# A change to a kernel

A Trainium2 kernel in Tile. Each change is traced through the code before it is run; then its result is given, and at the end why.

## The inputs

From the reference program:

~~~python
D_MODEL = 1024
BATCH = 1
SEQ = 256
DEPTH = 1
D_MIX = D_MODEL
RWKV_WIDTH = D_MIX // 2
RWKV_HEAD_DIM = 64
RWKV_HEADS = RWKV_WIDTH // RWKV_HEAD_DIM
DECAY_LORA = 64
ICLR_LORA = 64
GATE_LORA = 128
GLA_V_WIDTH = D_MIX - RWKV_WIDTH
GLA_HEADS = 4
GLA_DV = GLA_V_WIDTH // GLA_HEADS
GLA_DK = GLA_DV // 2
GLA_K_WIDTH = GLA_HEADS * GLA_DK
GLA_GATE_LORA = 16
GLA_TAU = 16.0
GLA_CHUNK = 16
N_GROUPS = 4
EXPERTS_PER_GROUP = 8
N_EXPERTS = N_GROUPS * EXPERTS_PER_GROUP
TOP_K = 2
D_EXPERT = 512
MOE_BLOCK = 128
RMS_EPS = 1e-6
RWKV_GN_EPS = 64e-5
RWKV_SPLITS = (RWKV_WIDTH, RWKV_WIDTH, RWKV_WIDTH, DECAY_LORA, DECAY_LORA, ICLR_LORA, ICLR_LORA, GATE_LORA)
GLA_SPLITS = (GLA_K_WIDTH, GLA_K_WIDTH, GLA_V_WIDTH, GLA_GATE_LORA, GLA_GATE_LORA, GLA_V_WIDTH)
RWKV_COLS = sum(RWKV_SPLITS)
D_IN_PROJ = RWKV_COLS + sum(GLA_SPLITS)
DEPTH_2 = 2
N_EVEN = (DEPTH_2 + 1) // 2
N_ODD = DEPTH_2 // 2
Q_BLOCK = 128
EPS = 1e-6
SB_HEADS = 8
SB_HEAD_DIM = 64
MLA_HEADS = 8
def setup_inputs(seed=0):
    out = dict(first_inputs(seed))
    for name, value in second_inputs(seed + 1).items():
        if name != "x":
            out[name + "_2"] = value
    return out
def setup_inputs(seed=0):
    import zlib
    import numpy as np
    out = dict(_drawn_inputs(seed))
    spreads = {}
    factors = {'rw_ln_b': 4.122,
     'moe_b_coarse': 3.5,
     'moe_b_fine': 3.016,
     'att_q_latent_norm_2': 5.425,
     'att_kv_latent_norm_2': 3.754,
     'att_q_norm_2': 3.385,
     'att_k_norm_2': 4.162,
     'ssm_norm_2': 42.958,
     'ssm_a_re_2': 200.0,
     'dffn_norm_2': 5.68,
     'moe_norm_2': 4.348,
     'ssm_a_im_2': 2.9,
     'ssm_log_dt_2': 2.913,
     'ssm_b_re_2': 2.863,
     'ssm_b_im_2': 3.255,
     'ssm_c_re_2': 2.995,
     'ssm_c_im_2': 2.827}
    for name, (base, spread) in spreads.items():
        noise = np.random.default_rng([zlib.crc32(name.encode()), seed]).standard_normal(out[name].shape)
        drawn = base * np.exp(spread * noise) if base else spread * noise
        out[name] = jnp.asarray(drawn.astype(out[name].dtype))
    for name, factor in factors.items():
        out[name] = (out[name] * factor).astype(out[name].dtype)
    return out
~~~

## The kernel

This version passes the check below. Parts that the changes do not touch are left out, as marked.

~~~python
import math
from contextlib import ExitStack
import concourse.bass as bass
import concourse.tile as tile
from concourse import _compat
from concourse import mybir
from concourse.masks import make_identity
def _quiet(msg, *args, **kwargs):
    pass
_compat.warn_once_per_call_stack = _quiet
try:
    _compat.log.warn_once_per_call_stack = _quiet
# ... lines 13 to 19 left out
OP = mybir.AluOpType
AX = mybir.AxisListType
PSUM = bass.MemoryType.PSUM
T = 256
D = 1024
RMS_EPS = 1e-6
def bc(ap, axis, n):
    a = ap.unsqueeze(axis)
    s = list(a.shape)
    s[axis] = n
    return a.to_broadcast(s)
class Kern:
# ... lines 32 to 42 left out
    def ps(self):
        return self.pp.tile([128, 512], F32, name=self.name("ps"), tag="ps")
# ... lines 45 to 59 left out
    def ahead(self, engine=None):
# ... lines 61 to 78 left out
                    hi, lo = e["parts"] = tuple(self.split_pool.tile([128, 4, 512], F32R, name=self.name(n), tag=n, bufs=self.n_split) for n in ("wh", "wl"))
# ... lines 80 to 87 left out
    def split(self, hi, lo, src, engine=None):
# ... lines 89 to 115 left out
    def by_feature(self, hT, cols, ps=None, ahead=True):
        ps = ps or [self.ps() for _ in range((len(cols) + 1) // 2)]
# ... lines 118 to 127 left out
    def by_token(self, hT, n=512):
        ps = [self.ps(), self.ps()]
# ... lines 130 to 143 left out
        self.i2 = c.tile([128, 64], F32, name="i2")
# ... lines 145 to 178 left out
        nc.gpsimd.affine_select(out=v, in_=v, pattern=[[-b, nb], [0, b]], compare_op=OP.is_ge, fill=0.0, base=0, channel_multiplier=1)
        nc.gpsimd.affine_select(out=v, in_=v, pattern=[[b, nb], [0, b]], compare_op=OP.is_ge, fill=0.0, base=b - 1, channel_multiplier=-1)
    def tri(self, out, in_, kind):
        sgn = 1 if kind[0] == "l" else -1
        self.nc.gpsimd.affine_select(out=out, in_=in_, pattern=[[sgn, in_.shape[1]]], compare_op=OP.is_gt if kind[1] == "t" else OP.is_ge,
                                     fill=0.0, base=0, channel_multiplier=-sgn)
# ... lines 185 to 190 left out
        junk = pool.tile([128, D], F32, name=self.name("junk"), tag=tag or "junk", bufs=2 if tag else 1)
# ... lines 192 to 195 left out
    def norm_T(self, pool, wvec, tag=None, between=None):
        nc = self.nc
        both = pool.tile([128, 2, 8, T], F32R, name=self.name("hT"), tag="hT", bufs=1)
        hT = [both[:, i] for i in range(2)]
        with ExitStack() as es:
            tmp = pool if tag else es.enter_context(self.tc.tile_pool(name=self.name("norm"), bufs=1, reuse_waits="tile"))
            xn = tmp.tile([128, 2, D], F32, name=self.name("xn"), tag=tag or "xn", bufs=1)
            for b in range(2):
                r = self.rstd(tmp, self.x[:, b, :], D)
                nc.vector.tensor_scalar(xn[:, b, :], self.x[:, b, :], r, None, OP.mult)
            if between:
                between()
            self.transpose_in(xn, wvec, hT)
        return hT
    def transpose_in(self, xn, wvec, parts=None, whole=None):
# ... lines 211 to 255 left out
CH = 64
NCH = 4
# ... lines 258 to 265 left out
def pe(t):
    return "pe", t, 0.15
def dve(n, k=1):
    return "dve", k * (66 + n) / 960, 0.13
def act(n, k=1):
    return "act", k * (130 + n) / 1200, 0.15
def pool(n, k=1):
    return "pool", k * (0.12 + n * 0.0022), 0.1
# ... lines 274 to 312 left out
class Mixer:
    def __init__(self, K, moe):
        self.K, self.moe = K, moe
    def masks(self, pool, tmp_pool):
        K, nc = self.K, self.K.nc
# ... lines 318 to 336 left out
        tmp = mk("mtmp", [128, 128], tmp_pool)
# ... lines 338 to 366 left out
        for c0 in (1920, 2432, 2976, 512, 0, 1024):
# ... lines 368 to 372 left out
    def run(self, more):
        K, tc = self.K, self.K.tc
        with tc.tile_pool(name="mix", bufs=1) as self.mid, tc.tile_pool(name="mix2", bufs=1) as self.late:
            with tc.tile_pool(name="front", bufs=1) as self.front:
                for nm in ("sig0", "sig1", "av0", "av1"):
                    self.cm(self.late, nm)
                K.slots(self.late, 1, 0, 4, "krk")
                K.constants(self.front)
                K.begin(0, self.front, 2)
                self.start()
                schedule(self.gla(), self.inputs())
            with tc.tile_pool(name="rec", bufs=1, reuse_waits="tile") as self.sb:
                more()
                K.begin(1)
                self.rwkv()
# ... lines 388 to 390 left out
        K, nc, a, mid, front = self.K, self.K.nc, self.K.a, self.mid, self.front
        V = K.vec
# ... lines 393 to 396 left out
        self.hT = K.norm_T(front, V["ln1_w"], "tok", between)
        K.go(1)
        self.w2, self.gz = front.tile([128, 2, 512], F32, name="w2"), front.tile([128, 2, 512], F32, name="gz")
        for i, nm in enumerate(("rw_w2", "rw_a2")):
# ... lines 401 to 426 left out
        ps = yield from self.K.by_feature(self.hT, cols)
# ... lines 428 to 430 left out
        ps = yield from self.K.by_token(self.hT)
# ... lines 432 to 434 left out
        K, nc, front = self.K, self.K.nc, self.front
# ... lines 436 to 449 left out
        K, nc, a, mid, front, V = self.K, self.K.nc, self.K.a, self.mid, self.front, self.K.vec
# ... lines 451 to 474 left out
        both = front.tile([128, 2, 2, 512], F32, name="tok", tag="tok")
# ... lines 476 to 504 left out
        for hp in range(2):
# ... lines 506 to 530 left out
        for hp in range(2):
# ... lines 532 to 539 left out
        K, nc, gp, V = self.K, self.K.nc, self.front, self.K.vec
        def need(x):
            return until(lambda: x in self.ready)
        def tile(name, shape=(128, 2, NCH, CH), pool=gp, tag=None, bufs=1):
            return pool.tile(list(shape), F32, name=K.name(name), tag=tag or name, bufs=bufs)
        def fl(t):
            return t.rearrange("p n c t -> p (n c t)")
# ... lines 547 to 569 left out
        qi, kb, qh, at = (tile(n, blk, self.late, t) for n, t in (("gqi", "sig0"), ("gkb", "sig1"), ("gqh", "av0"), ("gat", "av1")))
# ... lines 571 to 655 left out
    def tt(self, name, shape, bufs=1, tag=None):
        return self.sb.tile(shape, F32, name=self.K.name(name), tag=tag or name, bufs=bufs)
# ... lines 658 to 661 left out
        nc, sb = self.K.nc, self.sb
# ... lines 663 to 675 left out
        self.s0 = [sb.tile([128, 4, 2, CH], F32, name=f"s0{d}") for d in range(2)]
# ... lines 677 to 733 left out
        K, nc = self.K, self.K.nc
# ... lines 735 to 745 left out
        K, nc, V = self.K, self.K.nc, self.K.vec
# ... lines 747 to 761 left out
        for hp in range(2):
# ... lines 763 to 771 left out
        K, nc, V, mid = self.K, self.K.nc, self.K.vec, self.late
        c = (i, NCH - 1 - i)[d]
        def tile(name):
            return mid.tile([128, 4, CH], F32, name=K.name(name), tag=f"{name}{d}", bufs=1)
        def fl(t):
            t = t.rearrange("p n t -> p (n t)")
            return t[:, ::-1] if d else t
        cum, pex, pin, pinv, bb, kd = (tile(n) for n in ("cum", "pex", "pin", "pinv", "bb", "kd"))
# ... lines 780 to 815 left out
        K, nc = self.K, self.K.nc
# ... lines 817 to 821 left out
        def fl(t):
            return t.rearrange("p b t -> p (b t)")
# ... lines 824 to 879 left out
        K, nc = self.K, self.K.nc
# ... lines 881 to 890 left out
        def mm(lhs, rhs, out, add=None):
# ... lines 892 to 914 left out
        K, nc = self.K, self.K.nc
        i, c, ar, w1, w2, tt_ = s["i"], s["c"], s["ar"], s["w1"], s["w2"], s["tt"]
        s0 = self.s0[d]
# ... lines 918 to 970 left out
        K, nc, V = self.K, self.K.nc, self.K.vec
# ... lines 972 to 980 left out
        nc.tensor.matmul(p, K.bd64, y, start=True, stop=True)
# ... lines 982 to 987 left out
        nc.tensor.matmul(p, K.bd64, sq, start=True, stop=True)
# ... lines 989 to 1000 left out
        K, nc = self.K, self.K.nc
# ... lines 1002 to 1014 left out
        K, nc = self.K, self.K.nc
# ... lines 1016 to 1036 left out
        K, moe = self.K, self.moe
        yield from until(lambda: ("x", 0) in self.over and ("x", 1) in self.over and min(self.done["advanced"]) == NCH)
        xT = [self.mid.tile([128, D], F32, name=K.name("xT"), tag=("gate", "glaT")[b], bufs=1).rearrange("p (k t) -> p k t", k=8) if b else None for b in range(2)]
        junk = self.mid.tile([128, 2, D], F32, name="junk", tag="vbd", bufs=1)
# ... lines 1041 to 1053 left out
        for _ in range(6):
            next(last)
        for _ in lockstep(first, last):
# ... lines 1057 to 1068 left out
    nc.gpsimd.iota(t, pattern=[[-1, 8]], base=8, channel_multiplier=0, allow_small_or_imprecise_dtypes=True)
    nc.gpsimd.tensor_scalar(t, t, 1.0 / 16, None, OP.mult)
class Moe1:
# ... lines 1072 to 1075 left out
        def load(nm, e, rows, r0, n, c0=0, cols=512):
# ... lines 1077 to 1090 left out
    def __init__(self, K, sb=None):
        self.K, self.sb = K, sb
    def load_router(self):
        K, nc, a = self.K, self.K.nc, self.K.a
        P = 128
# ... lines 1096 to 1101 left out
        for nm, o, n in (("moe_b_coarse", 0, 4), ("moe_b_fine", 4, 32)):
# ... lines 1103 to 1106 left out
        self.m, self.ohg, self.f8, self.best, self.two = (
            K.const.tile([P, 2, n], F32, name=f"rt_{nm}") for nm, n in (("m", 1), ("g", 4), ("f8", 8), ("best", 8), ("two", 8)))
    def square(self, b, junk):
        K, r = self.K, self.rs[:, b:b + 1]
        K.nc.scalar.activation(junk, K.x[:, b, :], AF.Square, accum_out=r)
    def rstd(self, b):
        K, r = self.K, self.rs[:, b:b + 1]
        K.nc.scalar.activation(r, r, AF.Identity, bias=K.eps, scale=1.0 / D)
        K.nc.gpsimd.tensor_tensor(r, r, K.m_half, OP.pow)
    def turn(self, b, h, xT):
        K, nc = self.K, self.K.nc
# ... lines 1118 to 1136 left out
        co, fi, m, ohg = lg[:, 0:4], lg[:, 4:36].rearrange("p (g e) -> p g e", g=4), self.m[:, b], self.ohg[:, b]
        cand, top, own = tmp[:, 0:4], tmp[:, 4:5], tmp[:, 8:40].rearrange("p (g e) -> p g e", g=4)
        nc.vector.tensor_reduce(m, co, axis=AX.X, op=OP.max)
# ... lines 1140 to 1153 left out
    def t(self, name, shape, bufs=1, dt=F32, tag=None):
        tag = tag or name
        pool = self.sb2 if tag == "ghid" else self.sb
        return pool.tile(shape, dt, name=self.K.name(name), tag=tag, bufs=bufs)
    def route(self):
        K, nc, a, sb = self.K, self.K.nc, self.K.a, self.sb
        P = 128
        self.slot = self.t("slot", [P, self.CAP])
        nc.gpsimd.iota(self.slot, pattern=[[1, self.CAP]], base=1, channel_multiplier=0, allow_small_or_imprecise_dtypes=True)
        ones = self.t("ones", [P, P])
        nc.gpsimd.memset(ones, 1.0)
        before = self.t("before", [P, P])
# ... lines 1166 to 1182 left out
        def weights():
            co, f8, m, m1, e1 = lg[:, :, 0:4], self.f8, self.m, self.best[:, :, 0:1], self.two
# ... lines 1185 to 1211 left out
    def general(self):
        K, nc, tc, a = self.K, self.K.nc, self.K.tc, self.K.a
        idx, cnt = self.t("idx", [128, 32]), self.t("cnt", [128, 1])
        nc.gpsimd.iota(idx, pattern=[[1, 32]], base=0, channel_multiplier=0, allow_small_or_imprecise_dtypes=True)
# ... lines 1216 to 1223 left out
        with tc.If(self.n_over > 0):
            for b in range(2):
                hT = self.t("g_hT", [128, 8, 128], tag="xg")
# ... lines 1227 to 1241 left out
        K, pend = self.K, None
# ... lines 1243 to 1260 left out
        K, nc = self.K, self.K.nc
        P = 128
# ... lines 1263 to 1278 left out
        K, nc = self.K, self.K.nc
        P, g, oh = 128, s["g"], s["oh"]
# ... lines 1281 to 1290 left out
    def expert_group(self, s, beside, last):
# ... lines 1292 to 1325 left out
        hT = self.t("hidT", [P, 4, P], tag="ghid")
# ... lines 1327 to 1375 left out
class Phase:
    def __init__(self, K, sb):
        self.K, self.sb = K, sb
    def t(self, name, shape, bufs=1, dt=F32, tag=None):
        return self.sb.tile(shape, dt, name=self.K.name(name), tag=tag or name, bufs=bufs)
def out_loads(K, src, n_k):
    return [(K.w_load(src, k0, c0, 512), True) for c0 in (0, 512) for k0 in range(0, n_k, 4)]
def out_add(K, lhs, n_k):
    nc = K.nc
    for h in range(2):
        p = [K.ps() for _ in range(2)]
# ... lines 1387 to 1397 left out
def rope_table():
# ... lines 1399 to 1401 left out
    return np.concatenate([np.cos(ang), np.sin(ang)], axis=1).astype(np.float32)
class Attention(Phase):
    COLS = ((0, 512), (512, 512), (1024, 512), (1536, 416))
    @classmethod
# ... lines 1406 to 1419 stand in the diff
        for dst, src in ((lnf, row_bcast(a, "ln_f_w", D)), (self.rope, a["rope"].rearrange("(b p) f -> p b f", p=P)),
                         (self.wq, a["att_w_q_up_2"][0].rearrange("(c p) f -> p c f", p=P)), (self.wkv, a["att_w_kv_up_2"][0]),
                         (self.gq, row_bcast(a, "att_q_norm_2", 96)), (self.gk, row_bcast(a, "att_k_norm_2", 96))):
            nc.sync.dma_start(dst, src)
            yield
        ones = self.ones = t("ones", [P, P])
        nc.gpsimd.memset(ones, 1.0)
        self.after = t("after", [P, P])
        K.tri(self.after, ones, "ge")
        self.neg_s, self.neg_c = t("neg_s", [P, P]), t("neg_c", [P, 2, P])
        for m, kind in ((self.neg_s, "lt"), (self.neg_c[:, 1], "ge")):
            K.tri(m, ones, kind)
            nc.vector.tensor_scalar(m, m, 1.0, 1e30, OP.subtract, OP.mult)
        nc.gpsimd.memset(self.neg_c[:, 0], 0.0)
    def front(self, i):
        K, nc = self.K, self.K.nc
        h = slice(i * 512, (i + 1) * 512)
        for w in range(2):
            for b in range(2):
                if w:
                    nc.vector.tensor_tensor(K.x[:, b, h], K.x[:, b, h], self.lnf[:, h], OP.mult)
                nc.scalar.activation(K.ps(), K.x[:, b, h], AF.Square, accum_out=self.ss[:, w, b, i:i + 1])
    def run(self):
        K, nc, V = self.K, self.K.nc, self.K.vec
        P = 128
        ss, r = self.ss, self.r
        nc.vector.tensor_tensor(r, ss[:, :, :, 0], ss[:, :, :, 1], OP.add)
        r1, r2, q = r[:, 0], r[:, 1], self.q
        nc.vector.tensor_scalar(r1, r1, 1.0 / D, RMS_EPS, OP.mult, OP.add)
        nc.vector.reciprocal(q, r1)
        nc.vector.tensor_tensor(r2, r2, q, OP.mult)
        nc.vector.tensor_scalar(r2, r2, 1.0 / D, RMS_EPS, OP.mult, OP.add)
        nc.gpsimd.tensor_tensor(r, r, K.m_half.unsqueeze(2).to_broadcast([P, 2, 2]), OP.pow)
        nc.vector.tensor_tensor(r2, r2, r1, OP.mult)
        xn = self.t("xn", [P, 2, D], tag="kT")
        for b in range(2):
            nc.vector.tensor_scalar(xn[:, b], K.x[:, b], r2[:, b:b + 1], None, OP.mult)
        K.go()
        self.hT = [self.t(f"hT{i}", [P, 8, T], dt=F32R) for i in range(2)]
        K.transpose_in(xn, V["att_norm_2"], self.hT)
        for b in range(2):
            nc.gpsimd.tensor_scalar(K.x[:, b], K.x[:, b], r1[:, b:b + 1], None, OP.mult)
        self.kz, self.qT, self.kT = self.t("kz", [P, 4, 2, T]), self.t("qT", [P, 8, T]), self.t("kT", [P, 8, T])
        nc.gpsimd.memset(self.kz, 0.0)
        nc.gpsimd.memset(self.qT[96:128], 0.0)
        nc.gpsimd.memset(self.kT[96:128], 0.0)
        self.ready = set()
        sticks, softs = iter(range(4)), iter(range(4))
        schedule(self.latents(), self.expand(0), self.expand(1), *(self.softs(softs) for _ in range(2)), *(self.sticks(sticks) for _ in range(3)),
                 self.inputs(), self.output())
    def need(self, *xs):
        return until(lambda: all(x in self.ready for x in xs))
    def inputs(self):
        K, nc, V = self.K, self.K.nc, self.K.vec
# ... lines 1474 to 1481 left out
        for i in range(2):
            ps = yield from K.by_feature(self.hT, [0, 128, 256, 384])
            for hp in range(2):
                pv = ps[hp].rearrange("p (n t) -> p n t", n=2)
# ... lines 1486 to 1500 left out
    def latents(self):
        K, nc, V = self.K, self.K.nc, self.K.vec
# ... lines 1503 to 1506 left out
        parts = ((0, 256), (256, 128))
        yield act(384, 2)
        junk = self.t("qj", [P, 8, 96], 2, tag="lb").rearrange("p h d -> p (h d)")
# ... lines 1510 to 1530 left out
    def expand(self, b):
# ... lines 1532 to 1534 left out
        gq, gk, wq, wkv, rope, lat, latT, vm = self.gq, self.gk, self.wq, self.wkv, self.rope, self.lat, self.latT, self.vm
        def rope_apply(dst, src, b, n):
            cos, sin = (bc(rope[:, b, i * 16:i * 16 + 16], 1, n) for i in range(2))
            t1, t2 = (self.t(nm, [P, 8, 16], 2) for nm in ("rt1", "rt2"))
# ... lines 1539 to 1545 left out
        qn, junk = self.t("qn", [P, 8, 96], 2, tag="la"), self.t("qj", [P, 8, 96], 2, tag="lb")
# ... lines 1547 to 1572 left out
        for i in range(2):
# ... lines 1574 to 1576 left out
            pv = p.rearrange("p (h d) -> p h d", h=4)
# ... lines 1578 to 1580 left out
        junk = self.t("qj", [P, 8, 96], 2, tag="lb")
# ... lines 1582 to 1623 left out
    def stick(self, pr):
# ... lines 1625 to 1627 left out
        z, sp = self.t("sz", [P, 2, 384], 3), self.t("ssp", [P, 2, 384], 3)
# ... lines 1629 to 1667 left out
    def softmax(self, pr):
# ... lines 1669 to 1706 left out
        for h in range(2):
            q, hd = slice(h * 64, h * 64 + 64), 2 * pr + h
# ... lines 1709 to 1712 left out
def ffn_loads(K, experts):
    out = []
    steps = [(w, f) for w in experts for f in range(7)]
    for s in range(len(steps) + 1):
        if s < len(steps):
            (wg, wu, _), f = steps[s]
            out += [(w, k0, f * 512, 512) for w in (wg, wu) for k0 in (0, 4)]
        if s:
            (_, _, wd), f = steps[s - 1]
            out += [(wd, 4 * f, c0, 512) for c0 in (0, 512)]
    return [(K.w_load(*z), True) for z in out]
class DenseFfn(Phase):
    NF = 7
# ... lines 1726 to 1732 stand in the diff
        y = [K.ps() for _ in range(4)]
        def down(f, hid):
            for i in range(2):
                wd = K.take()[0]
                for b in range(2):
                    for j in range(4):
                        K.mm3(y[2 * b + i], [z[:, j, b * 128:(b + 1) * 128] for z in hid], [z[:, j, :] for z in wd], f == 0 and j == 0, f == self.NF - 1 and j == 3)
                if f == self.NF - 1:
                    for b in range(2):
                        o = K.x[:, b, i * 512:(i + 1) * 512]
                        nc.vector.tensor_tensor(o, o, y[2 * b + i], OP.add)
                K.done(ahead=(f < self.NF - 1 or i == 0))
        before = None
        for f in range(self.NF):
            hid = [self.t(f"hid{i}", [128, 4, T], 2, F32R) for i in range(2)]
            cols = [0, 128, 256, 384]
            pg, pu = drive(K.by_feature(hT, cols)), drive(K.by_feature(hT, cols))
            for hp in range(2):
                s = self.t("silu", [128, 512], 2)
                nc.scalar.activation(s, pg[hp], AF.Silu)
# ... lines 1753 to 1764 stand in the diff
            [(K.w_load(K.a["ssm_w_glu_2"][0], 0, c0, 512), True) for c0 in (1024, 0, 1536, 512)]
    def prepare(self, open_keep):
        K, nc, a = self.K, self.K.nc, self.K.a
        P, N = 128, self.NT
        keep = self.keep = open_keep()
        with K.tc.tile_pool(name="s5prep", bufs=1, reuse_waits="tile", side="right") as tp:
            def t(nm, shape, tag=None):
                return tp.tile(shape, F32, name=K.name("p_" + nm), tag=tag or nm, bufs=1)
            st = t("st", [N, 3, P])
            for i, nm in enumerate(("ssm_a_re_2", "ssm_a_im_2")):
                nc.sync.dma_start(st[:, i, :], bass.AP(tensor=a[nm].tensor, offset=a[nm].offset, ap=[[P, N], [1, P]]))
            ld = t("ld", [N, 2])
            nc.sync.dma_start(ld, bass.AP(tensor=a["ssm_log_dt_2"].tensor, offset=a["ssm_log_dt_2"].offset, ap=[[2, N], [1, 2]]))
            bre, bim = t("bre", [P, N, 16]), t("bim", [P, N, 16])
            for o, nm in ((bre, "ssm_b_re_2"), (bim, "ssm_b_im_2")):
                nc.sync.dma_start(o, bass.AP(tensor=a[nm].tensor, offset=a[nm].offset, ap=[[16, P], [16 * P, N], [1, 16]]))
# ... lines 1781 to 1783 left out
            for _ in range(18):
# ... lines 1785 to 1787 left out
            for i in range(3):
                nc.tensor.transpose(p[:, i * N:(i + 1) * N], st[:, i, :], K.ident[0:N, 0:N])
            prm = t("prm", [P, 3, N])
            nc.vector.tensor_copy(prm.rearrange("p i n -> p (i n)"), p[:, 0:3 * N])
            are, aim, dt = prm[:, 0], prm[:, 1], prm[:, 2]
            def tt(o, x, y, op):
                nc.vector.tensor_tensor(o, x, y, op)
            def cmul(o, x, y, tmp):
                tt(o[0], x[0], y[0], OP.mult)
                yield
                tt(tmp, x[1], y[1], OP.mult)
                yield
                tt(o[0], o[0], tmp, OP.subtract)
                yield
                tt(o[1], x[0], y[1], OP.mult)
                yield
                tt(tmp, x[1], y[0], OP.mult)
                yield
                tt(o[1], o[1], tmp, OP.add)
                yield
# ... lines 1808 to 1811 left out
            mag, th = t("mag", [P, N]), t("th", [P, N])
# ... lines 1813 to 1817 left out
            tt(th, aim, dt, OP.mult)
            def reduce(x, tmp):
                nc.vector.tensor_scalar(tmp, x, 1.0 / (2 * math.pi), 12582912.0, OP.mult, OP.add)
                nc.vector.tensor_scalar(tmp, tmp, -12582912.0, None, OP.add)
                for c in (6.28125, 2 * math.pi - 6.28125):
                    nc.vector.scalar_tensor_tensor(x, tmp, -c, x, OP.mult, OP.add)
                nc.vector.tensor_scalar(x, x, 3.1415925, -3.1415925, OP.min, OP.max)
            def cos_sin(co, si, x, tmp):
                nc.scalar.activation(si, x, AF.Sin)
                yield
                nc.scalar.activation(tmp, x, AF.Sin, scale=0.5)
                yield
                tt(tmp, tmp, tmp, OP.mult)
                yield
                nc.vector.tensor_scalar(co, tmp, -2.0, 1.0, OP.mult, OP.add)
                yield
# ... lines 1834 to 1845 stand in the diff
            tt(ph, bc(th[:, :], 2, CH), bc(j[:, :], 1, N), OP.mult)
            yield
# ... lines 1848 to 1861 stand in the diff
            yield
            tt(den, are, are, OP.mult)
            yield
            tt(tmp, aim, aim, OP.mult)
            yield
            tt(den, den, tmp, OP.add)
            yield
            nc.vector.reciprocal(den, den)
            yield
            nc.vector.tensor_scalar(aim, aim, -1.0, None, OP.mult)
# ... lines 1872 to 1886 stand in the diff
                for i in range(4):
                    nc.tensor.transpose(p[:, i * P:(i + 1) * P], cx[:, i].rearrange("p h n -> p (h n)"), K.ident)
                pv = p.rearrange("p (i h c) -> p i h c", h=2, c=16)
                for h in range(2):
# ... lines 1891 to 2027 stand in the diff
        K.split(self.yT[0][:, q, :], self.yT[1][:, q, :], o)
        self.ready.add(q)
    def glu(self):
        K, nc = self.K, self.K.nc
        P = 128
        for i in range(2):
            ps = [[K.ps() for _ in range(2)] for _ in range(2)]
# ... lines 2035 to 2047 left out
            else:
                for p in ps:
                    w = K.take()[0]
                    for k in range(4):
                        yield pe(1.3)
                        add(p, w, k)
                    K.done(ahead=False)
            for b in range(2):
                s = self.t("sg", [P, 512], 4, tag="pc")
                yield act(512)
                nc.scalar.activation(s, ps[0][b], AF.Tanh, scale=0.5)
                yield dve(512, 2)
                nc.vector.scalar_tensor_tensor(s, s, 1.0, ps[1][b], OP.add, OP.mult)
                o = K.x[:, b, i * 512:(i + 1) * 512]
                nc.vector.scalar_tensor_tensor(o, s, 0.5, o, OP.mult, OP.add)
class Moe2(Phase):
# ... lines 2064 to 2071 left out
    def loads(cls, K):
# ... lines 2073 to 2077 left out
        def load(nm, e, k0, c0, n):
            def fn(t):
                w = expert(nm, e)[:, k0 * 128:(k0 + 4 // n) * 128, c0 * 512:(c0 + n) * 512].rearrange("e (c p) f -> p (e c) f", p=128)
# ... lines 2081 to 2083 left out
        def rows(e, c0, n, h):
            def fn(t):
                w = expert("down", e)[:, c0 * 512:(c0 + n) * 512].rearrange("e (p q) c -> p (e q) c", q=4 * n)
# ... lines 2087 to 2090 left out
        for s in range(len(steps) + 1):
            if s < len(steps):
                e, c0, n = steps[s]
# ... lines 2094 to 2103 left out
    def route(self):
        K, nc, a, sb = self.K, self.K.nc, self.K.a, self.sb
# ... lines 2106 to 2202 left out
    def general(self):
# ... lines 2204 to 2210 left out
        with tc.If(self.n_over > 0):
            for b in range(2):
                xw, hT = self.t("g_xn", [128, D], 2, tag="xg"), self.t("g_hT", [128, 8, 128], 2, tag="hid")
# ... lines 2214 to 2266 left out
    def gather(self, e):
# ... lines 2268 to 2276 left out
        xs = [self.t("xs", [P, 512], 2) for _ in range(2)]
# ... lines 2278 to 2399 left out
def body(ctx, tc, a, out, dbg=None):
    K = Kern(ctx, tc, a)
    nc = K.nc
    def show(nm):
        if dbg is not None and nm in dbg:
            nc.scalar.dma_start(dbg[nm].rearrange("(b p) d -> p b d", p=128), K.x)
    def pool(name, side=None):
        return tc.tile_pool(name=name, bufs=1, reuse_waits="tile", side=side)
    K.plan([Mixer.loads(K), Mixer.out_loads(K) + Moe1.loads(K), Attention.loads(K), DenseFfn.loads(K) + S5.loads(K) + Moe2.loads(K)])
    for b in range(2):
        nc.sync.dma_start(K.x[:, b], a["x"][0, b * 128:(b + 1) * 128])
    moe, extra, keep = Moe1(K), ExitStack(), ExitStack()
    def more():
        moe.load_router()
        K.slots(extra.enter_context(pool("extra1", "right")), 4, 1, 6)
    Mixer(K, moe).run(more)
    show("x1")
    with pool("moe1") as moe.sb, pool("ring1") as rp, pool("moe1b") as moe.sb2, pool("ring1b") as rp2:
        K.slots(extra.enter_context(pool("extra2", "right")), 2, 1, 2)
        K.slots(rp2, 4, 1)
        K.slots(rp, 9, 1)
# ... lines 2421 to 2431 stand in the diff
            K.begin(2, rp, 2)
            att.sb = sp
            att.run()
            show("x3")
        with ExitStack() as rest:
            rp = rest.enter_context(pool("ring3"))
            K.slots(rp, 3, 3)
# ... lines 2439 to 2450 stand in the diff
            K.slots(sp, 5, 3)
            K.parts_as_slots(3)
            moe.sb = sp
# ... lines 2454 to 2456 left out
def kernel(**inputs):
# ... lines 2458 to 2462 left out
    for name, v in list(inputs.items()) + [("rope", rope_table())]:
# ... lines 2464 to 2466 left out
    out = nc.dram_tensor("out_0_dram", (1, T, D), F32, kind="ExternalOutput").ap()
    with tile.TileContext(nc) as tc, ExitStack() as ctx:
        ctx.enter_context(tc.manual_schedule())
# ... lines 2470 to 2472 left out
~~~

## The check

Each version is built for the chip and then run in the instruction-level simulator with its race detector on. The run must end, and the outputs must be finite and agree with the reference within bounds. A version can fail by a data race, a semaphore race, a deadlock, NaN or inf, wrong values, a read of memory that it has not written, or a refusal by the build. The simulator fills memory that was never written with NaN and refuses most reads of bytes that still belong to an earlier tile. Tile gives a tile its slot at its first write; tiles of one tag take their slots in the order in which the code first writes them, while other ready work may be reordered; a deadlock over slots is found when the kernel is built.

## Change 1, to the kernel above

~~~diff
--- before.py
+++ after.py
@@ -1406,14 +1406,14 @@
     def loads(cls, K):
         w = K.a["att_w_in_2"][0]
         return [(K.w_load(w, k0, c0, n), True) for c0, n in (cls.COLS[3],) + cls.COLS[:3] for k0 in (0, 4)] + out_loads(K, K.a["att_w_out_2"][0], 8)
-    def prepare(self, open_pool):
+    def prepare(self, open_pool, open_front):
         K, nc, a = self.K, self.K.nc, self.K.a
         P = 128
-        keep = open_pool()
+        keep, early = open_pool(), open_front()
         def t(name, shape):
             return keep.tile(shape, F32, name="att_" + name)
         self.ss, self.r, self.q = t("nss", [P, 2, 2, 2]), t("nr", [P, 2, 2]), t("nq", [P, 2])
-        lnf, self.rope = t("lnf", [P, D]), t("rope", [P, 2, 32])
+        lnf, self.rope = early.tile([P, D], F32, name="att_lnf"), t("rope", [P, 2, 32])
         self.wq, self.wkv = t("wq", [P, 2, 768]), t("wkv", [P, 1024])
         self.gq, self.gk = t("gq", [P, 96]), t("gk", [P, 96])
         self.lnf = lnf
@@ -1726,7 +1726,7 @@
     @classmethod
     def loads(cls, K):
         return ffn_loads(K, [tuple(K.a[f"dffn_w_{n}_2"][0] for n in ("gate", "up", "down"))])
-    def run(self):
+    def run(self, beside):
         K, nc = self.K, self.K.nc
         hT = K.norm_T(self.sb, K.vec["dffn_norm_2"], "xn")
         K.go()
@@ -1753,12 +1753,16 @@
                 nc.vector.tensor_tensor(s, s, pu[hp], OP.mult)
                 hi, lo = (z[:, 2 * hp:2 * hp + 2].rearrange("p n t -> p (n t)") for z in hid)
                 K.split(hi, lo, s)
+            for _ in range(3):
+                next(beside, None)
             if before is not None:
                 down(*before)
             before = (f, hid)
+        for _ in beside:
+            pass
         down(*before)
 class S5(Phase):
-    NT = 16
+    NT, L = 16, 4
     @staticmethod
     def loads(K):
         return [(K.w_load(K.a["ssm_w_in_2"][0], k0, 0, 512), True) for k0 in (0, 4)] + \
@@ -1834,12 +1838,14 @@
             tmp = t("tmp", [P, N])
             yield
             reduce(th, tmp)
-            lam = t("lam", [P, 2, N])
+            lam = self.lam = keep.tile([P, 2, N], F32, name="s5lam")
             yield
             yield from cos_sin(lam[:, 0], lam[:, 1], th, tmp)
             tt(lam, lam, bc(mag[:, :], 1, 2), OP.mult)
             j = t("j", [P, CH])
-            nc.gpsimd.iota(j, pattern=[[2, CH]], base=2, channel_multiplier=0, allow_small_or_imprecise_dtypes=True)
+            nc.gpsimd.iota(j, pattern=[[1, CH]], base=1, channel_multiplier=0, allow_small_or_imprecise_dtypes=True)
+            nc.vector.tensor_scalar(th, th, float(self.L), None, OP.mult)
+            reduce(th, tmp)
             ph, t2 = t("ph", [P, N, CH]), t("t2", [P, N, CH])
             self.cos, self.sin = keep.tile([P, N, CH], F32, name="s5cos"), keep.tile([P, N, CH], F32, name="s5sin")
             yield
@@ -1848,14 +1854,10 @@
             reduce(ph, t2)
             yield
             yield from cos_sin(self.cos, self.sin, ph, t2)
-            self.rho, self.turn = keep.tile([P, N], F32, name="s5rho"), keep.tile([P, 2, 2, N], F32, name="s5turn")
+            self.rho = keep.tile([P, N], F32, name="s5rho")
             tt(self.rho, mag, mag, OP.mult)
             yield
-            tt(self.turn[:, 0], bc(self.rho, 1, 2), bc(self.cos[:, :, CH - 1], 1, 2), OP.mult)
-            yield
-            tt(self.turn[:, 1, 1], self.rho, self.sin[:, :, CH - 1], OP.mult)
-            yield
-            nc.vector.tensor_scalar(self.turn[:, 1, 0], self.turn[:, 1, 1], -1.0, None, OP.mult)
+            tt(self.rho, self.rho, self.rho, OP.mult)
             one, den, co = t("one", [P, N]), t("den", [P, N]), t("co", [P, 2, N])
             yield
             nc.vector.tensor_scalar(one, lam[:, 0], -1.0, None, OP.add)
@@ -1872,15 +1874,13 @@
             yield
             yield from cmul((co[:, 0], co[:, 1]), (one, lam[:, 1]), (are, aim), tmp)
             tt(co, co, bc(den[:, :], 1, 2), OP.mult)
-            bb, t3 = t("bb", [P, 2, 2, N, 16], "ph"), t("t3", [P, N, 16], "t2")
+            L = self.L
             def wide(x):
                 return [bc(x[:, r], 2, 16) for r in range(2)]
             yield
-            yield from cmul((bb[:, 1, 0], bb[:, 1, 1]), (bre, bim), wide(co), t3)
-            yield from cmul((bb[:, 0, 0], bb[:, 0, 1]), (bb[:, 1, 0], bb[:, 1, 1]), wide(lam), t3)
-            cc = self.cc = keep.tile([P, 4, N, 16], F32, name="s5cc")
+            cc = self.cc = keep.tile([P, 2, N, 16], F32, name="s5cc")
             for r, cn in enumerate(cns):
-                cx = t("cx", [P, 4, 2, 64])
+                cx = t("cx", [P, 4, 2, 64], "t2")
                 nc.gpsimd.tensor_copy(cx, bc(cn[:, :, :], 2, 2))
                 yield
                 p = K.ps()
@@ -1891,137 +1891,137 @@
                     q = slice(h * 64, h * 64 + 64)
                     nc.scalar.activation(cc[q, r], pv[q, :, h, :], AF.Copy, scale=(1.0, -1.0)[r])
                 yield
-            lre, lim = wide(lam)
-            tt(cc[:, 2], cc[:, 0], lre, OP.mult)
-            yield
-            tt(t3, cc[:, 1], lim, OP.mult)
-            yield
-            tt(cc[:, 2], cc[:, 2], t3, OP.add)
-            yield
-            tt(cc[:, 3], cc[:, 1], lre, OP.mult)
-            yield
-            tt(t3, cc[:, 0], lim, OP.mult)
-            yield
-            tt(cc[:, 3], cc[:, 3], t3, OP.subtract)
+            t3 = t("t3", [P, N, 16], "t2")
             gm = t("gm", [P, 2])
             nc.gpsimd.memset(gm, 0.0)
             for g in range(2):
                 nc.gpsimd.memset(gm[g * 64:g * 64 + 64, g:g + 1], 1.0)
-            self.bT = keep.tile([P, 4, 2, 2, P], F32, name="s5bT")
-            self.cb = keep.tile([P, 4, 16], F32, name="s5cb")
-            for q in range(4):
-                for x in range(2):
-                    yield
+            self.bT = keep.tile([P, 4, L, 2, P], F32, name="s5bT")
+            self.cb = keep.tile([P, 4, L - 1, 16], F32, name="s5cb")
+            two = t("bb", [P, 2, 2, N, 16], "ph")
+            for x in range(L - 1, -1, -1):
+                bb, l = two[:, x % 2], L - 1 - x
+                yield from cmul((bb[:, 0], bb[:, 1]), (two[:, 1 - x % 2, 0], two[:, 1 - x % 2, 1]) if l else (bre, bim), wide(lam) if l else wide(co), t3)
+                for q in range(4):
                     p, exs = K.ps(), []
                     for r in range(2):
                         ex = tp.tile([P, 4, 2, 16], F32, name=K.name("p_ex"), tag="ex", bufs=2)
                         for g in range(2):
-                            nc.vector.tensor_scalar(ex[:, :, g, :], bb[:, x, r, 4 * q:4 * q + 4, :], gm[:, g:g + 1], None, OP.mult)
+                            nc.vector.tensor_scalar(ex[:, :, g, :], bb[:, r, 4 * q:4 * q + 4, :], gm[:, g:g + 1], None, OP.mult)
                         nc.tensor.transpose(p[:, r * P:(r + 1) * P], ex.rearrange("p i g c -> p (i g c)"), K.ident)
                         exs.append(ex)
                     nc.scalar.activation(self.bT[:, q, x].rearrange("p r n -> p (r n)"), p[:, 0:2 * P], AF.Copy)
-                p = K.ps()
-                for i in range(4):
-                    for r, ex in enumerate(exs):
-                        nc.tensor.matmul(p[32 * i:32 * i + 32, 0:16], ex[:, i].rearrange("p g c -> p (g c)"), cc[:, r, 4 * q + i, :], start=(r == 0), stop=(r == 1))
-                nc.scalar.activation(self.cb[:, q], p[:, 0:16], AF.Copy)
+                    if x:
+                        o = p[:, 2 * P:2 * P + 16]
+                        for i in range(4):
+                            for r, ex in enumerate(exs):
+                                nc.tensor.matmul(o[32 * i:32 * i + 32], ex[:, i].rearrange("p g c -> p (g c)"), cc[:, r, 4 * q + i, :], start=(r == 0), stop=(r == 1))
+                        nc.scalar.activation(self.cb[:, q, l], o, AF.Copy)
+                    yield
             yield
             self.gm = keep.tile([P, 2], F32, name="s5gm")
             nc.gpsimd.tensor_copy(self.gm, gm)
+    def matrices(self, pool, tp):
+        K, nc = self.K, self.K.nc
+        P, N, L = 128, self.NT, self.L
+        cT = self.cT = pool.tile([P, 2 * L, N, 2, 16], F32, name="s5cT")
+        own = self.own = pool.tile([P, 4 * (L - 1), 8, 16], F32, name="s5own")
+        powers, tmp = tp.tile([P, 2, 2, N, 16], F32, name="s5cl"), tp.tile([P, N, 16], F32, name="s5ct")
+        lre, lim = (bc(self.lam[:, r], 2, 16) for r in range(2))
+        c = self.cc
+        def tt(o, x, y, op):
+            nc.vector.tensor_tensor(o, x, y, op)
+        for x in range(L):
+            if x:
+                o = powers[:, x % 2]
+                for r, op in ((0, OP.add), (1, OP.subtract)):
+                    tt(o[:, r], c[:, r], lre, OP.mult)
+                    tt(tmp, c[:, 1 - r], lim, OP.mult)
+                    tt(o[:, r], o[:, r], tmp, op)
+                    yield
+                c = o
+            for r in range(2):
+                for h in range(2):
+                    nc.gpsimd.tensor_scalar(cT[:, 2 * x + r, :, h, :], c[:, r], self.gm[:, h:h + 1], None, OP.mult)
+                yield
+        for i in range(4):
+            o = own[:, (L - 1) * i:(L - 1) * (i + 1)]
+            nc.gpsimd.tensor_copy(o, bc(self.cb[:, i], 2, 8))
+            for sgn in (1, -1):
+                nc.gpsimd.affine_select(out=o, in_=o, pattern=[[0, L - 1], [-16 * sgn, 8], [0, 16]], compare_op=OP.is_ge, fill=0.0,
+                                        base=0 if sgn > 0 else 15, channel_multiplier=sgn)
+            yield
     def run(self):
         K, nc, V = self.K, self.K.nc, self.K.vec
         P, N = 128, self.NT
         hT = K.norm_T(self.sb, V["ssm_norm_2"], "X")
         K.ahead()
-        self.uz = self.t("uz", [P, 4, 4, 2, P])
-        nc.gpsimd.memset(self.uz, 0.0)
-        self.rhos = self.t("rhos", [P, N, CH], tag="junk")
-        nc.gpsimd.tensor_copy(self.rhos, bc(self.rho, 2, CH))
+        L, NB = self.L, T // self.L
+        self.rhos = self.t("rhos", [P, N, NB], tag="junk")
+        nc.gpsimd.tensor_copy(self.rhos, bc(self.rho, 2, NB))
         nc.gpsimd.memset(self.rhos[:, :, 0:1], 0.0)
-        self.cT = self.t("cT", [P, 4, N, 2, 16])
-        for h in range(2):
-            nc.gpsimd.tensor_scalar(self.cT[:, :, :, h, :], self.cc, self.gm[:, h:h + 1], None, OP.mult)
-        self.own = self.t("own", [P, 4, 8, 16])
-        nc.gpsimd.tensor_copy(self.own, bc(self.cb[:, :, :], 2, 8))
-        for sgn in (1, -1):
-            nc.gpsimd.affine_select(out=self.own, in_=self.own, pattern=[[0, 4], [-16 * sgn, 8], [0, 16]], compare_op=OP.is_ge, fill=0.0,
-                                    base=0 if sgn > 0 else 15, channel_multiplier=sgn)
-        self.u = self.t("u", [P, 4, 2, P])
+        self.u = self.t("u", [P, 4, L, NB])
         ps = drive(K.by_feature(hT, [0, 128, 256, 384], ahead=False))
-        pv = [p.rearrange("p (n t j) -> p n j t", n=2, j=2) for p in ps]
         for hp in range(2):
-            for i in range(4):
-                q, o = slice(32 * i, 32 * i + 32), self.uz[:, i, 2 * hp:2 * hp + 2]
-                if i % 2:
-                    nc.vector.tensor_copy(o[q], pv[hp][q])
-                else:
-                    nc.scalar.activation(o[q], pv[hp][q], AF.Copy)
-        for hp in range(2):
-            nc.scalar.activation(self.u[:, 2 * hp:2 * hp + 2], pv[hp], AF.Copy)
-        self.f = self.t("f", [P, 2, 2, N, CH], tag="hT")
-        self.X = self.t("X", [P, 2, 2, 4, P + 1])
+            o, p = self.u[:, 2 * hp:2 * hp + 2], ps[hp].rearrange("p (n t j) -> p n j t", n=2, j=L)
+            if hp:
+                nc.vector.tensor_copy(o, p)
+            else:
+                nc.scalar.activation(o, p, AF.Copy)
+        self.f = self.t("f", [P, 2, N, NB], tag="hT")
+        self.X = self.t("X", [P, 2, 2, 4, NB + 1])
         nc.gpsimd.memset(self.X[:, :, :, :, 0:1], 0.0)
         self.yT = [self.t(f"yT{i}", [P, 4, T], dt=F32R) for i in range(2)]
         self.ready = {("in", -1), ("out", -2), ("out", -1)}
         schedule(self.glu(), *(self.block(q) for q in (1, 2, 3, 0)))
     def block(self, q):
         K, nc, V = self.K, self.K.nc, self.K.vec
-        P = 128
+        P, L, NB = 128, self.L, T // self.L
         f, u, pairs = self.f, self.u, slice(4 * q, 4 * q + 4)
         yield from until(lambda: ("in", q - 1) in self.ready and ("out", q - 2) in self.ready)
-        for i2 in (0, 2):
-            yield pe(1.75)
-            p, n = K.ps(), slice(4 * q + i2, 4 * q + i2 + 2)
-            for i in range(2):
-                for r in range(2):
-                    c0 = (2 * i + r) * P
-                    for x in range(2):
-                        nc.tensor.matmul(p[:, c0:c0 + P], self.bT[:, q, x, r], self.uz[:, i2 + i, q, x], start=(x == 0), stop=(x == 1))
-            pc, sn = (self.t(nm, [P, 2, 2, 2, CH], 4) for nm in ("pc", "sn"))
-            for o, table in ((pc, self.cos), (sn, self.sin)):
-                yield dve(512)
-                nc.vector.tensor_tensor(o.rearrange("p i r c t -> p i (r c) t"), p.rearrange("p (i x t) -> p i x t", i=2, x=4), bc(table[:, n], 2, 4), OP.mult)
-            for r, op in ((0, OP.add), (1, OP.subtract)):
-                yield pool(256)
-                nc.gpsimd.tensor_tensor(f[:, r, :, n].rearrange("p c i t -> p i c t"), pc[:, :, r], sn[:, :, 1 - r], op)
+        yield pe(1.0)
+        p = K.ps()
+        pv = p.rearrange("p (i r t) -> p i r t", i=4, r=2)
+        for r in range(2):
+            for x in range(L):
+                for i in range(4):
+                    z = slice(32 * i, 32 * i + 32)
+                    nc.tensor.matmul(pv[:, i, r], self.bT[z, q, x, r], u[z, q, x], start=(x == 0), stop=(x == L - 1))
+        pc, sn = (self.t(nm, [P, 4, 2, NB], b) for nm, b in (("pc", 4), ("sn", 2)))
+        for o, table in ((pc, self.cos), (sn, self.sin)):
+            yield dve(512)
+            nc.vector.tensor_tensor(o, pv, bc(table[:, pairs], 2, 2), OP.mult)
+        for r, op in ((0, OP.add), (1, OP.subtract)):
+            yield pool(256)
+            nc.gpsimd.tensor_tensor(f[:, r, pairs], pc[:, :, r], sn[:, :, 1 - r], op)
         self.ready.add(("in", q))
-        def fl(x):
-            return x.rearrange("p n t -> p (n t)")
-        for c in range(2):
-            if c:
-                g = f[:, :, 0, pairs, CH - 1]
-                t0, t1 = (self.t(nm, [P, 2, 4], 2) for nm in ("ct0", "ct1"))
-                yield dve(100, 4)
-                nc.vector.tensor_tensor(t0, g, self.turn[:, 0, :, pairs], OP.mult)
-                nc.vector.tensor_tensor(t1, g[:, ::-1], self.turn[:, 1, :, pairs], OP.mult)
-                for z in (t0, t1):
-                    nc.vector.tensor_tensor(f[:, :, 1, pairs, 0], f[:, :, 1, pairs, 0], z, OP.add)
-            for r in range(2):
-                yield dve(256)
-                nc.vector.tensor_tensor_scan(fl(f[:, r, c, pairs]), fl(self.rhos[:, pairs]), fl(f[:, r, c, pairs]), 0.0, op0=OP.mult, op1=OP.add)
+        for r in range(2):
+            yield dve(256)
+            g = f[:, r, pairs].rearrange("p n t -> p (n t)")
+            nc.vector.tensor_tensor_scan(g, self.rhos[:, pairs].rearrange("p n t -> p (n t)"), g, 0.0, op0=OP.mult, op1=OP.add)
         X = self.X[:, q % 2]
+        pc, sn = (self.t(nm, [P, 2, 4, NB], b, tag=tag) for nm, tag, b in (("xc", "pc", 4), ("xs", "sn", 2)))
+        for o, table in ((pc, self.cos), (sn, self.sin)):
+            yield dve(512)
+            nc.vector.tensor_tensor(o, f[:, :, pairs], bc(table[:, pairs], 1, 2), OP.mult)
         for r, op in ((0, OP.subtract), (1, OP.add)):
-            parts = []
-            for j, table in enumerate((self.cos, self.sin) if r == 0 else (self.sin, self.cos)):
-                o = self.t(("xc", "xs")[j], [P, 4, 2, CH], 4, tag=("pc", "sn")[j])
-                yield dve(512)
-                nc.vector.tensor_tensor(o, f[:, j, :, pairs].rearrange("p c i t -> p i c t"), bc(table[:, pairs], 2, 2), OP.mult)
-                parts.append(o)
             on_dve = q == 3 and r == 1
-            yield dve(512) if on_dve else pool(512)
-            (nc.vector if on_dve else nc.gpsimd).tensor_tensor(X[:, r, :, 1:P + 1].rearrange("p i (c t) -> p i c t", c=2), *parts, op)
+            yield dve(256) if on_dve else pool(256)
+            (nc.vector if on_dve else nc.gpsimd).tensor_tensor(X[:, r, :, 1:NB + 1], pc[:, r], sn[:, 1 - r], op)
         self.ready.add(("out", q))
-        yield pe(1.5)
-        py = K.ps()[:, 0:T].rearrange("p (x t) -> p x t", x=2)
-        nc.tensor.matmul(py[:, 0], self.own[:, q].rearrange("p g c -> p (g c)"), u[:, q, 0], start=True, stop=False)
+        yield pe(1.6)
+        py = K.ps()[:, 0:T].rearrange("p (x t) -> p x t", x=L)
+        for l in range(L - 1):
+            nc.tensor.matmul(py[:, l:L - 1], self.own[:, (L - 1) * q + l].rearrange("p g c -> p (g c)"), u[:, q, 0:L - 1 - l], start=(l == 0), stop=False)
         for r in range(2):
-            for x in range(2):
+            for x in range(L):
                 for i in range(4):
-                    w = self.cT[:, (2, 0)[x] + r, 4 * q + i].rearrange("p h c -> p (h c)")
-                    nc.tensor.matmul(py[32 * i:32 * i + 32, x], w, X[:, r, i, x:x + P], start=False, stop=(r == 1 and x == 1))
+                    w = self.cT[:, 2 * ((x + 1) % L) + r, 4 * q + i].rearrange("p h c -> p (h c)")
+                    s0 = x // (L - 1)
+                    nc.tensor.matmul(py[32 * i:32 * i + 32, x], w, X[:, r, i, s0:s0 + NB], start=False, stop=(r == 1 and x == L - 1))
         o = self.t("yo", [P, T])
         yield dve(T)
-        nc.vector.scalar_tensor_tensor(o.rearrange("p (j x) -> p x j", x=2), u[:, q], V["ssm_d_2"][:, q:q + 1], py, OP.mult, OP.add)
+        nc.vector.scalar_tensor_tensor(o.rearrange("p (j x) -> p x j", x=L), u[:, q], V["ssm_d_2"][:, q:q + 1], py, OP.mult, OP.add)
         yield act(T)
         nc.scalar.activation(o, o, AF.Gelu_apprx_tanh)
         yield act(T)
@@ -2421,11 +2421,12 @@
         K.ahead()
         moe.route()
         s5 = S5(K, None)
-        att, consts = Attention(K, None), ExitStack()
+        att, consts, early = Attention(K, None), ExitStack(), ExitStack()
         def beside():
             yield from s5.prepare(lambda: (extra.close(), keep.enter_context(pool("keep", "right")))[1])
-            yield from att.prepare(lambda: consts.enter_context(pool("consts", "right")))
+            yield from att.prepare(*(lambda z=z, nm=nm: z.enter_context(pool(nm, "right")) for z, nm in ((consts, "consts"), (early, "early"))))
         moe.experts(beside(), att.front)
+        early.close()
         show("x2")
     with keep:
         with pool("att") as sp, pool("ring2") as rp, consts:
@@ -2439,12 +2440,13 @@
             K.begin(3, rp, 3)
             moe = Moe2(K, None)
             moe.load_router(rp)
-            with pool("ffn") as sp:
-                DenseFfn(K, sp).run()
-            show("x4")
-            with pool("s5") as sp:
-                s5.sb = sp
-                s5.run()
+            with pool("s5mats") as mats:
+                with pool("ffn") as sp:
+                    DenseFfn(K, sp).run(s5.matrices(mats, sp))
+                show("x4")
+                with pool("s5") as sp:
+                    s5.sb = sp
+                    s5.run()
             show("x5")
             keep.close()
             sp = rest.enter_context(pool("moe2"))
~~~

### Trace

1. The hunks in order.
   - `Attention.prepare`: `lnf` moves from pool "consts" to a new pool "early".
   - `DenseFfn.run`: drives a generator `beside`, three steps per `f`.
   - `S5`: `L = 4`; `lam` moves to `keep`; `j` counts from 1 in steps of 1; `th` is multiplied by 4; `rho` becomes `mag` to the fourth; `turn` goes.
   - `cc` shrinks to 2 parts; `cx` and `t3` share tag "t2"; `bT` becomes `[P,4,4,2,P]` and `cb` `[P,4,3,16]`.
   - `matrices` builds `cT` and `own` in "s5mats", with scratch in "ffn".
   - `S5.run`: `uz` goes; `u` becomes `[P,4,L,NB]`; `f`, `X` and `rhos` use NB = 64.
   - `block`: one PSUM tile `p` takes 32-row matmuls in the order r, x, i; the chunk correction goes; the `py` matmuls are redone.
   - `body`: the `early` and `s5mats` pools.

2. `lnf`: does a reader outlive `early`? The printed reads are in `front`, which `moe.experts(beside(), att.front)` receives; `early.close()` follows that call. `run` prints no read of `self.lnf`. The right-side order is keep, consts, early, and they close in reverse. Nothing is wrong here.

3. Right-side space during MoE1. `keep` after the change: lam 128, cos and sin 8192, rho 64, cc 2048, bT 16384, cb 768, gm 8, total 27592 bytes; before it was 21064. consts plus early come to about 17976, so about 45.6 KB. The attention phase grows by only 6528 − 4096 = 2432 bytes; its total cannot be formed from the printed lines.

4. Left-side space. "ffn", its small tiles apart: hT 16384, xn 8192, junk 4096, hid 16384, silu 4096, s5cl 4096, s5ct 1024, total 54272. With s5mats at 16384 + 6144 = 22528 that is 76800, and with the keep growth 83328. The old "s5" pool, its small norm tiles apart: 16384 + 8256 + 4096 + 16384 (uz) + 8192 + 2048 + 4096 + 8192 + 8192 + 128 + 8192 + 1024 = 85184, beside the same ring. The new peak is under one that was already held. The new "s5", its small tiles apart (hT 16384, X 8192, junk 4096, u 4096, pc 8192, sn 4096, yT 8192, yo 1024), is 54272 too. No refusal on space follows.

5. Parameters. `lam` is formed from the unscaled `th`, then `th` is multiplied by 4 and reduced, and `ph` = th·j for j = 1..64, which suits NB = 64 = CH. `rho` = (mag²)². The removed `turn` served the second chunk, and the scan now covers all 64 blocks at once, with `rhos[:, :, 0:1]` zero at each pair's start. Consistent.

6. Input powers. x = 3: l = 0, `two[:,1]` from bre, bim and co. x = 2: `two[:,0]` from `two[:,1]` times lam. x = 0: lam³B. So `bT[:,q,x]` holds B·lam^(3−x), and `cb` for l = 0..2 is written at x = 3, 2, 1. Every slot is filled before use. The `cb` matmuls write four 32-partition column tiles, each quadrant closing r = 0, 1 before the next opens. These values are sound.

7. `matrices`: are all 8 slices of `cT` written before `S5.run`? The yields are 2 + 3·4 + 4 = 18; seven trips of three make 21 calls, and `for _ in beside: pass` finishes any remainder. `powers` alternates: x = 1 writes slot 1, x = 2 slot 0 from slot 1, x = 3 slot 1 from slot 0. Its scratch is read before "ffn" ends. `own` at index (L−1)·i + l matches the read `(L - 1) * q + l`. Closed.

8. Output matmuls. `own` with l = 0 is the only `start=True`; it covers columns x = 0..2. Who starts x = 3? The Trainium skill's PSUM page says a `first_mm` matmul clears the written bits of the whole 2 KiB bank on the quadrants it writes, so the first matmul onto x = 3 overwrites. The old code relied on the same thing for `py[:, 1]`, which its `own` matmul never touched, so the passing version depends on bank-wide clearing. For x = 3, `s0 = 1` with cT power 0; for x < 3, `s0 = 0` with power x+1. Correct.

9. The input projection. `p` is `[128,512]` fp32, one bank. `pv[:, i, r]` is 64 columns starting at 128i + 64r. The loops are r, then x, then i, with
   `start=(x == 0), stop=(x == L - 1)`.
   Does each group keep its partial sum? For r = 0, x = 0:
   - i = 0 clears the bank's bits, writes columns 0..63 and sets their bits;
   - i = 1 starts: the output has 128 partitions, so all four quadrants of the bank are cleared, columns 0..63 included, and then bits 128..191 are set;
   - i = 2 clears again and sets 256..319;
   - i = 3 clears again and sets 384..447.

   At x = 1, i = 0 has no start and finds its bits clear, so it overwrites columns 0..63 and the x = 0 product is lost. The same holds for i = 1 and 2. Only i = 3 adds. At x = 2 and x = 3 all the bits are set and all four add. With r = 1 the pattern repeats on its own columns; r = 0 is complete by then and its data stays.

10. Could the row slices make the groups independent? `z` selects rows 32i of the stationary and moving operands, which is the contraction side. The outputs all span partitions 0..127, so every start covers every quadrant. The removed loop ran x innermost, so each group closed before the next start. The suspicion of step 9 stands.

11. Size of the loss. For three of every four pairs, the token at position 4j never enters the state of its block; its weight is lam³B. The scan carries that gap into every later token, and `py` adds it into the output through `cT`. The values stay finite. The `ssm_b` and `ssm_c` inputs are scaled up by about 3, so this is not a rounding difference.

12. A second matter in the same loop. Consecutive i are different row tiles (0, 32, 64, 96) writing one bank. The skill's PSUM page says different row tiles may not access one bank at the same time and that software must order them; queue order does not cover row tiles. The old `uz` was zero-padded, so all matmuls had K = 128. This is a possible bank conflict, dependent on overlap in time and on the detector modelling it.

13. Remaining places. `pc`/`xc` share four slots of 2 KiB and `sn`/`xs` two, and each is consumed within its block. `X[:, q % 2]` is guarded by `("out", q - 2)`. Neither adds a fault.

14. Weighing: the lost x = 0 terms follow on every schedule from the order of the start flags. The row-tile conflict could stop the run earlier but depends on timing. The forecast is finite, wrong values, with the bank conflict as the runner-up.

Verdict before the run: it gives wrong values (chance of passing: 4 in 100).

### Result

The version failed with a data race.

~~~text
PsumBankConflict: PSUM bank conflict (core 0): PE WRITE(ps_1517_9250) and the earlier PE WRITE(ps_1517_9250) both use PSUM bank 4, partitions 0-31, and nothing orders them: the earlier instruction is PE instruction #4992 and engine PE is only synchronized with PE instructions through #4967. PSUM collision: two Tensor Engine matmuls from different row tiles (stationary operands at SBUF partitions 0 and 32, tiling mode 32x128) write the same PSUM bank quadrant (partitions 0-127 and 0-127) without ordering. The PE array runs different row tiles of one tiling mode concurrently; on trn2 this is NRT error 1004 (PSUM_COLLISION) at 4 or more fp32 columns per matmul and silently wrong sums at 1-2 columns.
Prior Instruction I-9251 :  PE Matmult wait:S[Activation_49]>=621 out=[dt.float32@ps_1517_9250_set:[[512, 128], [1, 64]]] in=[dt.float32@u_1503_9132_set:[[1024, 32], [1, 64]], dt.float32@s5bT_4465_set:[[4096, 32], [1, 128]]] start_tensor_calc=True stop_tensor_calc=False tile_size=(32, 128) tile_position=(0, 0) 
Current Instruction I-9252 :  PE Matmult out=[dt.float32@ps_1517_9250_set+128:[[512, 128], [1, 64]]] in=[dt.float32@u_1503_9132_set+32768:[[1024, 32], [1, 64]], dt.float32@s5bT_4465_set+131072:[[4096, 32], [1, 128]]] start_tensor_calc=True stop_tensor_calc=False tile_size=(32, 128) tile_position=(32, 0) 
~~~

## Trying a fix

Step 12's row-tile conflict: in bank 4, I-9251 (i = 0, operands at partition 0) and I-9252 (i = 1, partition 32) write `ps_1517_9250` unordered. A separate PSUM tile per `i` cures it; finishing each group of one `i` and one `r` before the next start flag also closes step 9's lost sums.

~~~diff
--- before.py
+++ after.py
@@ -1980,16 +1980,15 @@
         f, u, pairs = self.f, self.u, slice(4 * q, 4 * q + 4)
         yield from until(lambda: ("in", q - 1) in self.ready and ("out", q - 2) in self.ready)
-        yield pe(1.0)
-        p = K.ps()
-        pv = p.rearrange("p (i r t) -> p i r t", i=4, r=2)
-        for r in range(2):
-            for x in range(L):
-                for i in range(4):
-                    z = slice(32 * i, 32 * i + 32)
-                    nc.tensor.matmul(pv[:, i, r], self.bT[z, q, x, r], u[z, q, x], start=(x == 0), stop=(x == L - 1))
         pc, sn = (self.t(nm, [P, 4, 2, NB], b) for nm, b in (("pc", 4), ("sn", 2)))
-        for o, table in ((pc, self.cos), (sn, self.sin)):
-            yield dve(512)
-            nc.vector.tensor_tensor(o, pv, bc(table[:, pairs], 2, 2), OP.mult)
+        for i in range(4):
+            yield pe(0.5)
+            z = slice(32 * i, 32 * i + 32)
+            pv = K.ps()[:, 0:2 * NB].rearrange("p (r t) -> p r t", r=2)
+            for r in range(2):
+                for x in range(L):
+                    nc.tensor.matmul(pv[:, r], self.bT[z, q, x, r], u[z, q, x], start=(x == 0), stop=(x == L - 1))
+            for o, table in ((pc, self.cos), (sn, self.sin)):
+                yield dve(128)
+                nc.vector.tensor_tensor(o[:, i], pv, bc(table[:, 4 * q + i], 1, 2), OP.mult)
         for r, op in ((0, OP.add), (1, OP.subtract)):
             yield pool(256)
~~~

Each PSUM tile now receives one row tile, and a bank is reused only after both VectorE products have read it. Each `r` group ends before the next start flag. The loop takes four PSUM tiles per block, but both readers of one are issued before the next is taken, so slot deadlock is unlikely. `pc` and `sn` stay open across more yields within their slot counts. The main risk is a numerical fault that the race hid. Chance of passing: 84 in 100.

The patched version passed the check.

The pass confirms that the row tiles no longer share an unordered bank; the patched version was not run on a chip. The patch cures the fault and keeps the 32-row slices. It gives up the one-bank tile and one product per table for all four pairs. Step 9's loss goes because each group of one `i` and one `r` now ends before the next start flag in its bank; the failing loop ended r = 0 before r = 1 but interleaved the four `i`.

## Why change 1 failed

The deciding rule is in the message and in the Trainium skill's PSUM page: matmuls from different row tiles of one tiling mode may not write one bank × quadrant without ordering, and disjoint columns do not help. In the kernel before the change, zero-padded `self.uz` kept K = 128, one row position. The fault is real on a chip too: the message gives error 1004 at 4 or more columns, and here there are 64.

The trace in hindsight. Step 14 went wrong: "The row-tile conflict could stop the run earlier but depends on timing." Step 12 had the right pair and rule, yet called it a "possible bank conflict, dependent on overlap in time and on the detector modelling it". The check's detector asks whether anything orders the accesses, and the printed loop has no wait between i = 0 and i = 1, on any schedule. That first pair precedes any wrong value reaching an output.

Step 9's arithmetic agrees with the bank-wide clearing of step 8 and was a second fault. The run stopped before it could show: not run.

The recounted sums in steps 3, 4 and 7 hold.

To carry over. When matmuls take row slices of their operands, as after a change that drops zero padding, check whether two in different row tiles of one tiling mode write one PSUM bank and quadrant with nothing ordering them. Queue order alone does not order them, and separate columns do not excuse them.
